# FFN input projection: a second Winograd block on k-tiles 4 and 5, operand sums built partly by accumulating DMA, and rescheduled activation sums

A Trainium2 kernel in Tile, reviewed for correctness before it was run.

## The reference

~~~python
import math
import jax, jax.numpy as jnp
from jax import lax
import numpy as np
D_MODEL = 2048
BATCH = 1
SEQ = 256
DEPTH = 2
CHUNK = 64
HEAD_DIM = 128
A_Q_HEADS = 8
A_KV_HEADS = 2
A_WINDOW = 128
A_PREV_CHUNKS = A_WINDOW // CHUNK
B_HEADS = 4
B_QK_DIM = HEAD_DIM // 2
B_V_DIM = HEAD_DIM
B_QBLOCK = 128
C_HEADS = 4
C_PREV_CHUNKS = 8
REL_CLIP = 256
FFN_HIDDEN = int(math.ceil(8 * D_MODEL / 3 / 256)) * 256
ROPE_THETA = 10000.0
LN_EPS = 1e-5
DEEPNORM_ALPHA = (2 * DEPTH) ** 0.25
DEEPNORM_BETA = (8 * DEPTH) ** -0.25
NEG_INF = -1e30
A_Q_W = A_Q_HEADS * HEAD_DIM
A_KV_W = A_KV_HEADS * HEAD_DIM
B_QK_W = B_HEADS * 2 * B_QK_DIM
B_V_W = B_HEADS * B_V_DIM
C_W = C_HEADS * HEAD_DIM
IN_SPLITS = [A_Q_W, A_KV_W, A_KV_W, B_QK_W, B_QK_W, B_V_W, C_W, C_W, C_W]
V_SEGMENTS = (2, 5, 8)
IN_WIDTH = sum(IN_SPLITS)
IN_OFFSETS = [int(o) for o in np.cumsum(IN_SPLITS)[:-1]]
kernel_name = "hybrid_chunk_causal_gated_trunk"
def layer_norm(x, g, b):
    xf = x.astype(jnp.float32)
    mu = jnp.mean(xf, axis=-1, keepdims=True)
    var = jnp.mean(jnp.square(xf - mu), axis=-1, keepdims=True)
    y = (xf - mu) * lax.rsqrt(var + LN_EPS) * g.astype(jnp.float32) + b.astype(jnp.float32)
    return y.astype(x.dtype)
def rope_tables(seq, dim):
    pos = jnp.arange(seq, dtype=jnp.float32)
    inv = 1.0 / (ROPE_THETA ** (jnp.arange(0, dim, 2, dtype=jnp.float32) / dim))
    ang = pos[:, None] * inv[None, :]
    ang = jnp.concatenate([ang, ang], axis=-1)
    return jnp.cos(ang), jnp.sin(ang)
def apply_rope(t, cos, sin):
    half = t.shape[-1] // 2
    t1, t2 = t[..., :half], t[..., half:]
    rot = jnp.concatenate([-t2, t1], axis=-1)
    return t * cos.astype(t.dtype) + rot * sin.astype(t.dtype)
def to_heads(t, h):
    b, s, _ = t.shape
    return t.reshape(b, s, h, -1).transpose(0, 2, 1, 3)
def from_heads(t):
    b, h, s, d = t.shape
    return t.transpose(0, 2, 1, 3).reshape(b, s, h * d)
def band_gather(t, n_prev):
    b, h, s, d = t.shape
    nc = s // CHUNK
    tc = t.reshape(b, h, nc, CHUNK, d)
    tp = jnp.pad(tc, ((0, 0), (0, 0), (n_prev, 0), (0, 0), (0, 0)))
    band = jnp.stack([tp[:, :, i:i + nc] for i in range(n_prev + 1)], axis=3)
    return band.reshape(b, h, nc, (n_prev + 1) * CHUNK, d)
def band_valid(nc, n_prev):
    src = jnp.arange(nc)[:, None] + jnp.arange(n_prev + 1)[None, :] - n_prev
    return jnp.repeat(src >= 0, CHUNK, axis=1)
def window_sink_gqa(q, k, v, sinks):
    b, hq, s, d = q.shape
    hkv = k.shape[1]
    g = hq // hkv
    nc = s // CHUNK
    qc = q.reshape(b, hkv, g, nc, CHUNK, d)
    kb = band_gather(k, A_PREV_CHUNKS)
    vb = band_gather(v, A_PREV_CHUNKS)
    sc = jnp.einsum('bkgcqd,bkcjd->bkgcqj', qc, kb).astype(jnp.float32) * (d ** -0.5)
    valid = band_valid(nc, A_PREV_CHUNKS)
    sc = jnp.where(valid[:, None, :], sc, NEG_INF)
    sink = jnp.broadcast_to(sinks.astype(jnp.float32).reshape(1, hkv, g, 1, 1, 1), sc.shape[:-1] + (1,))
    p = jax.nn.softmax(jnp.concatenate([sc, sink], axis=-1), axis=-1)[..., :-1]
    o = jnp.einsum('bkgcqj,bkcjd->bkgcqd', p.astype(v.dtype), vb)
    return o.reshape(b, hq, s, d)
def diff_attention(q, k, v, lam, sub_g, lam_init):
    b, h, _, s, dq = q.shape
    dv = v.shape[-1]
    nb = s // B_QBLOCK
    qb = jnp.moveaxis(q.reshape(b, h, 2, nb, B_QBLOCK, dq), 3, 0)
    kchunk = jnp.arange(s) // CHUNK
    scale = dq ** -0.5
    def block(args):
        qi, bi = args
        qchunk = (bi * B_QBLOCK + jnp.arange(B_QBLOCK)) // CHUNK
        mask = kchunk[None, :] <= qchunk[:, None]
        sc = jnp.einsum('bhmqd,bhmkd->bhmqk', qi, k).astype(jnp.float32) * scale
        p = jax.nn.softmax(jnp.where(mask, sc, NEG_INF), axis=-1)
        a = p[:, :, 0] - lam * p[:, :, 1]
        return jnp.einsum('bhqk,bhkd->bhqd', a.astype(v.dtype), v)
    o = lax.map(block, (qb, jnp.arange(nb)))
    o = jnp.moveaxis(o, 0, 2).reshape(b, h, s, dv)
    of = o.astype(jnp.float32)
    of = of * lax.rsqrt(jnp.mean(jnp.square(of), axis=-1, keepdims=True) + LN_EPS)
    of = of * sub_g.astype(jnp.float32) * (1.0 - lam_init)
    return of.astype(v.dtype)
def chunk_relbias_attention(q, k, v, rel_bias):
    b, h, s, d = q.shape
    nc = s // CHUNK
    j = (C_PREV_CHUNKS + 1) * CHUNK
    qc = q.reshape(b, h, nc, CHUNK, d)
    kb = band_gather(k, C_PREV_CHUNKS)
    vb = band_gather(v, C_PREV_CHUNKS)
    dist = C_PREV_CHUNKS * CHUNK + jnp.arange(CHUNK)[:, None] - jnp.arange(j)[None, :]
    idx = jnp.clip(dist, -REL_CLIP, REL_CLIP) + REL_CLIP
    bias = rel_bias.astype(jnp.float32)[:, idx]
    sc = jnp.einsum('bhcqd,bhcjd->bhcqj', qc, kb).astype(jnp.float32) * (d ** -0.5) + bias[None, :, None]
    valid = band_valid(nc, C_PREV_CHUNKS)
    sc = jnp.where(valid[:, None, :], sc, NEG_INF)
    p = jax.nn.softmax(sc, axis=-1)
    o = jnp.einsum('bhcqj,bhcjd->bhcqd', p.astype(v.dtype), vb)
    return o.reshape(b, h, s, d)
def setup_inputs(seed: int = 0) -> dict:
    key = jax.random.key(seed)
    ks = jax.random.split(key, 24)
    f32 = jnp.float32
    col_scale = jnp.concatenate([
        jnp.full((w,), DEEPNORM_BETA if i in V_SEGMENTS else 1.0, f32) for i, w in enumerate(IN_SPLITS)])
    nrm = lambda k, shape: jax.random.normal(k, shape, f32)
    return {
        "x": nrm(ks[0], (BATCH, SEQ, D_MODEL)),
        "w_in": nrm(ks[1], (DEPTH, D_MODEL, IN_WIDTH)) * (D_MODEL ** -0.5) * col_scale,
        "sinks": nrm(ks[2], (DEPTH, A_Q_HEADS)) * 0.5,
        "lambda_q1": nrm(ks[3], (DEPTH, B_QK_DIM)) * 0.1,
        "lambda_k1": nrm(ks[4], (DEPTH, B_QK_DIM)) * 0.1,
        "lambda_q2": nrm(ks[5], (DEPTH, B_QK_DIM)) * 0.1,
        "lambda_k2": nrm(ks[6], (DEPTH, B_QK_DIM)) * 0.1,
        "diff_norm_g": 1.0 + 0.02 * nrm(ks[7], (DEPTH, B_V_DIM)),
        "rel_bias": nrm(ks[8], (DEPTH, C_HEADS, 2 * REL_CLIP + 1)) * 0.1,
        "w_br_a": nrm(ks[9], (DEPTH, A_Q_W, D_MODEL)) * (A_Q_W ** -0.5),
        "w_br_b": nrm(ks[10], (DEPTH, B_V_W, D_MODEL)) * (B_V_W ** -0.5),
        "w_br_c": nrm(ks[11], (DEPTH, C_W, D_MODEL)) * (C_W ** -0.5),
        "w_gate": nrm(ks[12], (DEPTH, D_MODEL, 3 * D_MODEL)) * (D_MODEL ** -0.5),
        "b_gate": nrm(ks[13], (DEPTH, 3 * D_MODEL)) * 0.02,
        "w_out": nrm(ks[14], (DEPTH, D_MODEL, D_MODEL)) * (D_MODEL ** -0.5) * DEEPNORM_BETA,
        "ln1_g": 1.0 + 0.02 * nrm(ks[15], (DEPTH, D_MODEL)),
        "ln1_b": 0.02 * nrm(ks[16], (DEPTH, D_MODEL)),
        "w_ffn_in": nrm(ks[17], (DEPTH, D_MODEL, 2 * FFN_HIDDEN)) * (D_MODEL ** -0.5),
        "w_ffn_out": nrm(ks[18], (DEPTH, FFN_HIDDEN, D_MODEL)) * (FFN_HIDDEN ** -0.5) * DEEPNORM_BETA,
        "ln2_g": 1.0 + 0.02 * nrm(ks[19], (DEPTH, D_MODEL)),
        "ln2_b": 0.02 * nrm(ks[20], (DEPTH, D_MODEL)),
    }
def reference(x, w_in, sinks, lambda_q1, lambda_k1, lambda_q2, lambda_k2, diff_norm_g, rel_bias,
              w_br_a, w_br_b, w_br_c, w_gate, b_gate, w_out, ln1_g, ln1_b,
              w_ffn_in, w_ffn_out, ln2_g, ln2_b):
    b, s, _ = x.shape
    cos_a, sin_a = rope_tables(s, HEAD_DIM)
    cos_b, sin_b = rope_tables(s, B_QK_DIM)
    for l in range(DEPTH):
        h = x @ w_in[l]
        aq, ak, av, bq, bk, bv, cq, ck, cv = jnp.split(h, IN_OFFSETS, axis=-1)
        aq = apply_rope(to_heads(aq, A_Q_HEADS), cos_a, sin_a)
        ak = apply_rope(to_heads(ak, A_KV_HEADS), cos_a, sin_a)
        ya = from_heads(window_sink_gqa(aq, ak, to_heads(av, A_KV_HEADS), sinks[l]))
        bq = apply_rope(bq.reshape(b, s, B_HEADS, 2, B_QK_DIM).transpose(0, 2, 3, 1, 4), cos_b, sin_b)
        bk = apply_rope(bk.reshape(b, s, B_HEADS, 2, B_QK_DIM).transpose(0, 2, 3, 1, 4), cos_b, sin_b)
        lam_init = 0.8 - 0.6 * math.exp(-0.3 * l)
        lam = (jnp.exp(jnp.sum(lambda_q1[l].astype(jnp.float32) * lambda_k1[l].astype(jnp.float32)))
               - jnp.exp(jnp.sum(lambda_q2[l].astype(jnp.float32) * lambda_k2[l].astype(jnp.float32)))
               + lam_init)
        yb = from_heads(diff_attention(bq, bk, to_heads(bv, B_HEADS), lam, diff_norm_g[l], lam_init))
        yc = from_heads(chunk_relbias_attention(to_heads(cq, C_HEADS), to_heads(ck, C_HEADS),
                                                to_heads(cv, C_HEADS), rel_bias[l]))
        ga, gb, gc = jnp.split(jax.nn.sigmoid(x @ w_gate[l] + b_gate[l]), 3, axis=-1)
        mix = ga * (ya @ w_br_a[l]) + gb * (yb @ w_br_b[l]) + gc * (yc @ w_br_c[l])
        x = layer_norm(DEEPNORM_ALPHA * x + mix @ w_out[l], ln1_g[l], ln1_b[l])
        f_gate, f_up = jnp.split(x @ w_ffn_in[l], 2, axis=-1)
        x = layer_norm(DEEPNORM_ALPHA * x + (jax.nn.silu(f_gate) * f_up) @ w_ffn_out[l], ln2_g[l], ln2_b[l])
    return x
_drawn_inputs = setup_inputs
def setup_inputs(seed=0):
    import zlib
    import numpy as np
    out = dict(_drawn_inputs(seed))
    spreads = {}
    factors = {'sinks': 62.178,
     'lambda_q1': 3.452,
     'lambda_k1': 3.622,
     'lambda_q2': 4.016,
     'diff_norm_g': 8.0,
     'rel_bias': 42.672,
     'b_gate': 8.0}
    for name, (base, spread) in spreads.items():
        noise = np.random.default_rng([zlib.crc32(name.encode()), seed]).standard_normal(out[name].shape)
        drawn = base * np.exp(spread * noise) if base else spread * noise
        out[name] = __import__('jax').numpy.asarray(drawn.astype(out[name].dtype))
    for name, factor in factors.items():
        out[name] = (out[name] * factor).astype(out[name].dtype)
    return out
~~~

## The kernel before

This version passed the check below.

~~~python
import math
from contextlib import ExitStack
import concourse.bass as bass
import concourse.tile as tile
from concourse import mybir
from concourse.masks import make_identity
from concourse._compat import with_exitstack
F32 = mybir.dt.float32
F32R = mybir.dt.float32r
AF = mybir.ActivationFunctionType
ALU = mybir.AluOpType
AX = mybir.AxisListType
P = 128
D = 2048
SEQ = 256
NT = SEQ // P
DEPTH = 2
NCH = 4
CW = 512
FFN = 5632
NFC = FFN // CW
AQ = 8
NHB, NHC = 4, 4
ALPHA = (2 * DEPTH) ** 0.25
EPS = 1e-5
NEG = -1e30
UK = 2
@with_exitstack
def trunk_kernel(ctx: ExitStack, tc: tile.TileContext, x, w_in, sinks, lq1, lk1, lq2, lk2, diff_g,
                 rel_bias, w_br_a, w_br_b, w_br_c, w_gate, b_gate, w_out, ln1_g, ln1_b,
                 w_ffn_in, w_ffn_out, ln2_g, ln2_b, cos_a, sin_a, cos_b, sin_b, out):
    nc = tc.nc
    PS = bass.MemoryType.PSUM
    const = ctx.enter_context(tc.tile_pool(name="const", bufs=1))
    wpool = ctx.enter_context(tc.tile_pool(name="w", bufs=1))
    act = ctx.enter_context(tc.tile_pool(name="act", bufs=1))
    scr = ctx.enter_context(tc.tile_pool(name="scr", bufs=1))
    psA = ctx.enter_context(tc.tile_pool(name="psA", bufs=4, space=PS))
    psX = ctx.enter_context(tc.tile_pool(name="psX", bufs=4, space=PS))
    def split(h, l, src, scale=None):
        if scale is None:
            nc.scalar.copy(h, src)
            nc.vector.tensor_sub(l, src, h.bitcast(F32))
        else:
            nc.scalar.activation(h, src, AF.Copy, scale=scale)
            nc.vector.scalar_tensor_tensor(out=l, in0=src, scalar=scale, in1=h.bitcast(F32),
                                           op0=ALU.mult, op1=ALU.subtract)
    def block(src, k0, c0):
        return src[k0 * P:(k0 + UK) * P, c0:c0 + CW].rearrange("(k p) n -> p k n", p=P)
    def load_raw(src, k0, c0):
        raw = wpool.tile([P, UK, CW], F32, tag="raw", name="raw", bufs=5)
        nc.sync.dma_start(raw, block(src, k0, c0))
        return raw
    def split_unit(raw):
        h = wpool.tile([P, UK, CW], F32R, tag="wh", name="wh", bufs=6)
        l = wpool.tile([P, UK, CW], F32R, tag="wl", name="wl", bufs=6)
        nc.scalar.copy(h, raw)
        nc.vector.tensor_sub(l, raw, h.bitcast(F32))
        return h, l
    def load_unit(src, k0, c0):
        return split_unit(load_raw(src, k0, c0))
    side = []
    def pump():
        while side:
            try:
                return next(side[0])
            except StopIteration:
                side.pop(0)
    def drain():
        while side:
            pump()
    def gemm(src, kw0, nk, c0, lhs, tail=0):
        acc = [psA.tile([P, CW], F32, tag="acc", name="acc") for _ in range(NT)]
        def mm3(t, kt, w, j):
            (wh, wl), (ah, al) = w, lhs(kt, t)
            nc.tensor.matmul(acc[t], ah, wh[:, j, :], start=kt == 0, stop=False)
            nc.tensor.matmul(acc[t], ah, wl[:, j, :], start=False, stop=False)
            nc.tensor.matmul(acc[t], al, wh[:, j, :], start=False, stop=kt == nk - 1)
        for k in range(0, nk - tail, UK):
            lhs(k, 0)
            w = load_unit(src, kw0 + k, c0)
            for j in range(UK):
                for t in range(NT):
                    mm3(t, k + j, w, j)
            pump()
        ws = [(k, load_unit(src, kw0 + k, c0)) for k in range(nk - tail, nk, UK)]
        for t in range(NT):
            for k, w in ws:
                for j in range(UK):
                    mm3(t, k + j, w, j)
        return acc
    def tmp(name):
        return scr.tile([P, CW], F32, tag="tmp", name=name, bufs=6)
    def aux(name):
        return psX.tile([P, CW], F32, tag="aux", name=name)
    def bcast(vec, c0, name):
        t = scr.tile([P, CW], F32, tag="bc", name=name, bufs=4)
        nc.gpsimd.dma_start(t, vec[c0:c0 + CW].partition_broadcast(P))
        return t
    def transpose4(src, name):
        pt = aux(name)
        pv = pt.rearrange("p (a b) -> p a b", a=4)
        for i in range(4):
            nc.tensor.transpose(pv[:, i, :], src[:, i * P:(i + 1) * P], ident)
        return pv
    ident = const.tile([P, P], F32, name="ident")
    make_identity(nc, ident)
    xh = [[None] * NT for _ in range(NCH)]
    xl = [[None] * NT for _ in range(NCH)]
    def set_x(c, t, src):
        pv = transpose4(src, "xTp")
        xh[c][t] = act.tile([P, 4, P], F32R, tag=f"xh{c}{t}", name=f"xh{c}{t}")
        xl[c][t] = act.tile([P, 4, P], F32R, tag=f"xl{c}{t}", name=f"xl{c}{t}")
        split(xh[c][t], xl[c][t], pv)
    def x_lhs(kt, t):
        c = kt // 4
        if xh[c][t] is None:
            x0 = [tmp("x0") for _ in range(NT)]
            for u in range(NT):
                nc.sync.dma_start(x0[u], x[0, u * P:(u + 1) * P, c * CW:(c + 1) * CW])
            for u in range(NT):
                set_x(c, u, x0[u])
        return xh[c][t][:, kt % 4, :], xl[c][t][:, kt % 4, :]
    mask_a = const.tile([P, 3 * P], F32, name="mask_a")
    mask_b = const.tile([P, 3 * P], F32, name="mask_b")
    for m in (mask_a, mask_b):
        nc.gpsimd.memset(m, 0.0)
        nc.gpsimd.memset(m[0:64, 64:128], NEG)
        nc.gpsimd.memset(m[0:64, 320:384], NEG)
    nc.gpsimd.memset(mask_a[64:128, 128:192], NEG)
    mhalf = const.tile([P, 1], F32, name="mhalf")
    nc.gpsimd.memset(mhalf, -0.5)
    xdram = None
    for layer in range(DEPTH):
        lam_init = 0.8 - 0.6 * math.exp(-0.3 * layer)
        def head_slots(reg, i0, n):
            ts = [act.tile([P, CW], F32, tag=f"{reg}{i0 + i}", name=f"{reg}{i0 + i}") for i in range(n // 2)]
            return [t[:, j * SEQ:(j + 1) * SEQ] for t in ts for j in range(2)]
        def rope(src, cos, sin, nh, hd):
            half = hd // 2
            w = nh * hd
            sv = src.rearrange("p (h d) -> p h d", d=hd)
            m1, m2 = tmp("rope1"), tmp("rope2")
            a = m1[:, :w].rearrange("p (h d) -> p h d", d=hd)
            b = m2[:, :w].rearrange("p (h d) -> p h d", d=hd)
            nc.vector.tensor_mul(a, sv, cos.unsqueeze(1).broadcast_to([P, nh, hd]))
            nc.vector.tensor_mul(b[:, :, :half], sv[:, :, half:],
                                 sin[:, :half].unsqueeze(1).broadcast_to([P, nh, half]))
            nc.vector.tensor_mul(b[:, :, half:], sv[:, :, :half],
                                 sin[:, half:].unsqueeze(1).broadcast_to([P, nh, half]))
            nc.vector.tensor_add(m1[:, :w], m1[:, :w], m2[:, :w])
            return m1
        def qk_heads(acc, ncols, slots, kind):
            rs = []
            for t in range(NT):
                src = acc[t][:, :ncols]
                if kind == "a":
                    r = rope(src, ca[:, t, :], sa[:, t, :], ncols // P, P)
                elif kind == "b":
                    r = rope(src, cb[:, t, :], sb[:, t, :], ncols // 64, 64)
                else:
                    r = tmp("qk")
                    nc.scalar.copy(r[:, :ncols], src)
                rs.append(r)
            def heads():
                for t, r in enumerate(rs):
                    yield
                    pt = aux("qkT")
                    for i in range(ncols // P):
                        nc.tensor.transpose(pt[:, i * P:(i + 1) * P], r[:, i * P:(i + 1) * P], ident)
                    for i, s in enumerate(slots):
                        nc.scalar.copy(s[:, t * P:(t + 1) * P], pt[:, i * P:(i + 1) * P])
                yield
            side.append(heads())
        def v_heads(acc, col0, slots):
            for i, s in enumerate(slots):
                for t in range(NT):
                    nc.scalar.copy(s[:, t * P:(t + 1) * P], acc[t][:, col0 + i * P:col0 + (i + 1) * P])
        wi = w_in[layer]
        def exps(qs, ks, scale, bias, sk=None):
            att = scr.tile([P, 2, 2, 3 * P], F32, tag="att", name="att", bufs=2)
            e, pT = att[:, 0], att[:, 1].rearrange("p m (j k) -> p m j k", j=3)
            for m in range(2):
                ps = aux("s")
                nc.tensor.matmul(ps[:, 0:P], qs[m][:, 0:P], ks[m][:, 0:P], start=True, stop=True)
                nc.tensor.matmul(ps[:, P:3 * P], qs[m][:, P:SEQ], ks[m], start=True, stop=True)
                nc.vector.scalar_tensor_tensor(out=e[:, m, :], in0=ps[:, 0:3 * P], scalar=scale, in1=bias[m],
                                               op0=ALU.mult, op1=ALU.add)
            seg = [e[:, :, 0:P], e[:, :, P:3 * P]]
            nm = scr.tile([P, NT, 2], F32, tag="nm", name="nm", bufs=4)
            for t in range(NT):
                nc.vector.tensor_reduce(nm[:, t, :], seg[t], AX.X, ALU.max, negate=True)
            if sk is not None:
                nc.vector.tensor_tensor(nm, nm, nsink[:, sk].unsqueeze(1).broadcast_to([P, NT, 2]), ALU.min)
            sm = scr.tile([P, NT, 2], F32, tag="sm", name="sm", bufs=4)
            for t in range(NT):
                for m in range(2):
                    nc.scalar.activation(seg[t][:, m, :], seg[t][:, m, :], AF.Exp, bias=nm[:, t, m:m + 1],
                                         accum_out=sm[:, t, m:m + 1])
            if sk is not None:
                es = scr.tile([P, NT, 2], F32, tag="es", name="es", bufs=4)
                nc.vector.tensor_add(es, nm, sink[:, sk].unsqueeze(1).broadcast_to([P, NT, 2]))
                nc.scalar.activation(es, es, AF.Exp)
                nc.vector.tensor_add(sm, sm, es)
            rs = scr.tile([P, NT, 2], F32, tag="rc", name="rc", bufs=4)
            nc.vector.reciprocal(rs, sm)
            return seg, rs, pT
        def wait(n):
            for _ in range(n):
                yield
        def transposed(seg, pT, n):
            for m in range(n):
                a = aux("pTp")
                nc.tensor.transpose(a[:, 0:P], seg[0][:, m, :], ident)
                for j in range(2):
                    nc.tensor.transpose(a[:, (1 + j) * P:(2 + j) * P], seg[1][:, m, j * P:(j + 1) * P], ident)
                nc.scalar.copy(pT[:, m, :, :], a[:, 0:3 * P].rearrange("p (j k) -> p j k", j=3))
        def pv_heads(seg, rs, pT, vs, yh, yl, i0):
            for t in range(NT):
                nc.vector.tensor_mul(seg[t], seg[t], rs[:, t, :].unsqueeze(2).broadcast_to([P, 2, P * (t + 1)]))
            yield from wait(3)
            transposed(seg, pT, 2)
            yield
            py = aux("y")
            yv = py.rearrange("p (m q) -> p m q", m=2)
            for m in range(2):
                v = vs[m].rearrange("p (t d) -> p t d", t=NT)
                nc.tensor.matmul(yv[:, m, 0:P], v[:, 0, :], pT[:, m, 0, :], start=True, stop=True)
                nc.tensor.matmul(yv[:, m, P:SEQ], v[:, 0, :], pT[:, m, 1, :], start=True, stop=False)
                nc.tensor.matmul(yv[:, m, P:SEQ], v[:, 1, :], pT[:, m, 2, :], start=False, stop=True)
            split(yh[:, i0:i0 + 2, :], yl[:, i0:i0 + 2, :], yv)
            yield
        def attn_a(h0, aq, ak, av, yh, yl):
            kv = h0 // 4
            seg, rs, pT = exps([aq[h0], aq[h0 + 1]], [ak[kv]] * 2, P ** -0.5, [mask_a] * 2, slice(h0, h0 + 2))
            yield from pv_heads(seg, rs, pT, [av[kv]] * 2, yh, yl, h0 % 4)
        def attn_c(h0, cq, ck, cv, yh, yl):
            seg, rs, pT = exps([cq[h0], cq[h0 + 1]], [ck[h0], ck[h0 + 1]], P ** -0.5,
                           [relb[:, h0 + i, :] for i in range(2)])
            yield from pv_heads(seg, rs, pT, [cv[h0], cv[h0 + 1]], yh, yl, h0)
        def attn_b(h, bq, bk, bv, yh, yl):
            seg, rs, pT = exps([bq[h][0:64], bq[h][64:128]], [bk[h][0:64], bk[h][64:128]], 64 ** -0.5, [mask_b] * 2)
            nc.vector.tensor_scalar_mul(rs[:, :, 1], rs[:, :, 1], lam)
            for t in range(NT):
                nc.vector.tensor_scalar_mul(seg[t][:, 1, :], seg[t][:, 1, :], rs[:, t, 1:2])
                nc.vector.scalar_tensor_tensor(out=seg[t][:, 0, :], in0=seg[t][:, 0, :], scalar=rs[:, t, 0:1],
                                               in1=seg[t][:, 1, :], op0=ALU.mult, op1=ALU.subtract)
            yield from wait(3)
            transposed(seg, pT, 1)
            yield
            po = aux("o")
            ov = po[:, :SEQ].rearrange("p (t d) -> p t d", t=NT)
            v = bv[h].rearrange("p (t d) -> p t d", t=NT)
            nc.tensor.matmul(ov[:, 0, :], pT[:, 0, 0, :], v[:, 0, :], start=True, stop=True)
            nc.tensor.matmul(ov[:, 1, :], pT[:, 0, 1, :], v[:, 0, :], start=True, stop=False)
            nc.tensor.matmul(ov[:, 1, :], pT[:, 0, 2, :], v[:, 1, :], start=False, stop=True)
            ss = scr.tile([P, NT], F32, tag="ss", name="ss", bufs=4)
            o = tmp("osb")[:, :SEQ].rearrange("p (t d) -> p t d", t=NT)
            for t in range(NT):
                nc.scalar.activation(o[:, t, :], ov[:, t, :], AF.Square, accum_out=ss[:, t:t + 1])
            nc.vector.tensor_scalar(out=ss, in0=ss, scalar1=1.0 / P, scalar2=EPS, op0=ALU.mult, op1=ALU.add)
            rstd = scr.tile([P, NT], F32, tag="ors", name="ors", bufs=4)
            nc.gpsimd.tensor_tensor(rstd, ss, mhalf.broadcast_to([P, NT]), ALU.pow)
            for t in range(NT):
                nc.vector.tensor_scalar_mul(o[:, t, :], ov[:, t, :], rstd[:, t:t + 1])
            yield from wait(3)
            pt = aux("oT")
            for t in range(NT):
                nc.tensor.transpose(pt[:, t * P:(t + 1) * P], o[:, t, :], ident)
            split(yh[:, h, :], yl[:, h, :], pt[:, :SEQ], scale=gcol)
            yield
        def ychunk(i):
            return (act.tile([P, 4, SEQ], F32R, tag=f"rh{i}", name=f"rh{i}"),
                    act.tile([P, 4, SEQ], F32R, tag=f"rl{i}", name=f"rl{i}"))
        aq, ak, av = head_slots("fa", 0, 8), head_slots("fa", 4, 2), head_slots("fa", 5, 2)
        acc = gemm(wi, 0, 16, 1024, x_lhs)
        if layer == 0:
            ca = const.tile([P, NT, P], F32, name="ca")
            sa = const.tile([P, NT, P], F32, name="sa")
            cb = const.tile([P, NT, 64], F32, name="cb")
            sb = const.tile([P, NT, 64], F32, name="sb")
            for dst, src in ((ca, cos_a), (sa, sin_a), (cb, cos_b), (sb, sin_b)):
                nc.sync.dma_start(dst, src.rearrange("(t p) d -> p t d", p=P))
        sink = const.tile([P, AQ], F32, tag="sink", name="sink")
        nc.sync.dma_start(sink, sinks[layer].partition_broadcast(P))
        nsink = const.tile([P, AQ], F32, tag="nsink", name="nsink")
        nc.vector.tensor_scalar_mul(nsink, sink, -1.0)
        lv = const.tile([P, 4, 64], F32, tag="lv", name="lv")
        for i, v in enumerate((lq1, lk1, lq2, lk2)):
            nc.sync.dma_start(lv[:, i, :], v[layer].partition_broadcast(P))
        lp = const.tile([P, 2, 64], F32, tag="lp", name="lp")
        nc.vector.tensor_mul(lp, lv[:, 0::2, :], lv[:, 1::2, :])
        ls = const.tile([P, 2], F32, tag="ls", name="ls")
        nc.vector.tensor_reduce(ls, lp, AX.X, ALU.add)
        le = const.tile([P, 2], F32, tag="le", name="le")
        nc.scalar.activation(le, ls, AF.Exp)
        lam = const.tile([P, 1], F32, tag="lam", name="lam")
        nc.vector.tensor_sub(lam, le[:, 0:1], le[:, 1:2])
        nc.vector.tensor_scalar_add(lam, lam, lam_init)
        gcol = const.tile([P, 1], F32, tag="gcol", name="gcol")
        nc.sync.dma_start(gcol, diff_g[layer].rearrange("(p o) -> p o", o=1))
        nc.vector.tensor_scalar_mul(gcol, gcol, 1.0 - lam_init)
        relb = const.tile([P, NHC, 3 * P], F32, tag="relb", name="relb")
        for h in range(NHC):
            raw = tmp("hank")[:, :SEQ]
            row = rel_bias[layer, h]
            nc.sync.dma_start(raw, bass.AP(row.tensor, row.offset + 129, [[1, P], [1, SEQ]]))
            nc.vector.tensor_add(relb[:, h, 0:P], raw[:, 0:P][:, ::-1], mask_b[:, 0:P])
            nc.vector.tensor_add(relb[:, h, P:3 * P], raw[:, ::-1], mask_b[:, P:3 * P])
        qk_heads(acc, 256, ak, "a")
        v_heads(acc, 256, av)
        acc = gemm(wi, 0, 16, 0, x_lhs)
        qk_heads(acc, 512, aq[0:4], "a")
        y0 = ychunk(0)
        for h0 in (0, 2):
            side.append(attn_a(h0, aq, ak, av, *y0))
        acc = gemm(wi, 0, 16, 512, x_lhs)
        qk_heads(acc, 512, aq[4:8], "a")
        y1 = ychunk(1)
        for h0 in (4, 6):
            side.append(attn_a(h0, aq, ak, av, *y1))
        bk, bq, bv = head_slots("fb", 0, 4), head_slots("fb", 2, 4), head_slots("fb", 4, 4)
        qk_heads(gemm(wi, 0, 16, 2048, x_lhs), 512, bk, "b")
        v_heads(gemm(wi, 0, 16, 2560, x_lhs), 0, bv)
        drain()
        qk_heads(gemm(wi, 0, 16, 1536, x_lhs), 512, bq, "b")
        y2 = ychunk(2)
        for h in range(NHB):
            side.append(attn_b(h, bq, bk, bv, *y2))
        ck, cv, cq = head_slots("fa", 0, 4), head_slots("fa", 2, 4), head_slots("fa", 4, 4)
        qk_heads(gemm(wi, 0, 16, 3584, x_lhs), 512, ck, "c")
        v_heads(gemm(wi, 0, 16, 4096, x_lhs), 0, cv)
        qk_heads(gemm(wi, 0, 16, 3072, x_lhs), 512, cq, "c")
        y3 = ychunk(3)
        for h0 in (0, 2):
            side.append(attn_c(h0, cq, ck, cv, *y3))
        ys = [y0, y1, y2, y3]
        mix = [[None] * NT for _ in range(NCH)]
        mixT = [None] * NCH
        for b, (wbr, nk, y0i) in enumerate(((w_br_a, 8, 0), (w_br_b, 4, 2), (w_br_c, 4, 3))):
            def y_lhs(kt, t, y0i=y0i):
                yh, yl = ys[y0i + kt // 4]
                return yh[:, kt % 4, t * P:(t + 1) * P], yl[:, kt % 4, t * P:(t + 1) * P]
            for c in range(NCH):
                bg = bcast(b_gate[layer], b * D + c * CW, "bg")
                acc = gemm(w_gate[layer], 0, 16, b * D + c * CW, x_lhs)
                gs = []
                for t in range(NT):
                    g = tmp("gate")
                    nc.vector.tensor_add(g, acc[t], bg)
                    nc.scalar.activation(g, g, AF.Sigmoid)
                    gs.append(g)
                if b == 0 and c == 0:
                    drain()
                acc = gemm(wbr[layer], 0, nk, c * CW, y_lhs)
                for t in range(NT):
                    if b == 0:
                        mix[c][t] = act.tile([P, CW], F32, tag=f"fb{c * NT + t}", name=f"mix{c}{t}")
                        nc.vector.tensor_mul(mix[c][t], gs[t], acc[t])
                    else:
                        nc.vector.tensor_mul(gs[t], gs[t], acc[t])
                        nc.vector.tensor_add(mix[c][t], mix[c][t], gs[t])
                if b == 2:
                    mixT[c] = ychunk(c)
                    for t in range(NT):
                        pv = transpose4(mix[c][t], "mixTp")
                        s = slice(t * P, (t + 1) * P)
                        split(mixT[c][0][:, :, s], mixT[c][1][:, :, s], pv)
        def new_stats():
            return [scr.tile([P, NCH, 6], F32, tag="bst", name="bst", bufs=4) for _ in range(NT)]
        def norm_params(gv, bv_):
            def load(v, c, i):
                if i < 6:
                    t = act.tile([P, CW], F32, tag=f"fa{i}", name="lnp")
                else:
                    t = scr.tile([P, CW], F32, tag="bc", name="lnp", bufs=4)
                nc.gpsimd.dma_start(t, v[c * CW:(c + 1) * CW].partition_broadcast(P))
                return t
            return [(load(gv, c, 2 * c), load(bv_, c, 2 * c + 1)) for c in range(NCH)]
        def layer_norm(t, r, stats, params, finish):
            mv = scr.tile([P, 2], F32, tag="mv", name="mv", bufs=4)
            nc.vector.bn_aggr(mv, stats[t])
            rstd = scr.tile([P, 1], F32, tag="rstd", name="rstd", bufs=4)
            nc.vector.tensor_scalar_add(rstd, mv[:, 1:2], EPS)
            nc.gpsimd.tensor_tensor(rstd, rstd, mhalf, ALU.pow)
            for c in range(NCH):
                g, bb = params[c]
                nc.vector.scalar_tensor_tensor(out=r[c][t], in0=r[c][t], scalar=mv[:, 0:1], in1=g,
                                               op0=ALU.subtract, op1=ALU.mult)
                nc.vector.scalar_tensor_tensor(out=r[c][t], in0=r[c][t], scalar=rstd, in1=bb,
                                               op0=ALU.mult, op1=ALU.add)
                finish(c, t)
        def r_lhs(tiles):
            def f(kt, t):
                a, b = tiles[kt // 4]
                return a[:, kt % 4, t * P:(t + 1) * P], b[:, kt % 4, t * P:(t + 1) * P]
            return f
        r = [[None] * NT for _ in range(NCH)]
        stats = new_stats()
        lnp = norm_params(ln1_g[layer], ln1_b[layer])
        for c in range(NCH):
            xs = []
            for t in range(NT):
                xt = tmp("xres")
                s = x[0] if layer == 0 else xdram
                nc.gpsimd.dma_start(xt, s[t * P:(t + 1) * P, c * CW:(c + 1) * CW])
                xs.append(xt)
            acc = gemm(w_out[layer], 0, 16, c * CW, r_lhs(mixT), tail=8 if c == NCH - 1 else 0)
            for t in range(NT):
                r[c][t] = act.tile([P, CW], F32, tag=f"fb{c * NT + t}", name=f"r{c}{t}")
                nc.vector.scalar_tensor_tensor(out=r[c][t], in0=xs[t], scalar=ALPHA, in1=acc[t],
                                               op0=ALU.mult, op1=ALU.add)
                nc.vector.bn_stats(stats[t][:, c, :], r[c][t])
                if c == NCH - 1:
                    layer_norm(t, r, stats, lnp, lambda c, t: set_x(c, t, r[c][t]))
        if layer < DEPTH - 1:
            xdram = nc.dram_tensor(f"x_res{layer}", [SEQ, D], F32).ap()
            def finish(c, t):
                nc.gpsimd.dma_start(xdram[t * P:(t + 1) * P, c * CW:(c + 1) * CW], r[c][t])
                set_x(c, t, r[c][t])
        else:
            def finish(c, t):
                nc.sync.dma_start(out[0, t * P:(t + 1) * P, c * CW:(c + 1) * CW], r[c][t])
        sums = {}
        turn = [0]
        def sum_tile(i, name):
            if i < 6:
                return act.tile([P, 4, P], F32R, tag=f"fa{i}", name=name)
            if i < 8:
                i -= 6
                if i == 0:
                    sums["pair"] = const.tile([P, 2, 4, P], F32R, tag="relb", name=name)
                return sums["pair"][:, i]
            return scr.tile([P, 4, P], F32R, tag="bc", name=name, bufs=4)
        def x_sums():
            for c in range(NCH):
                z = []
                for t in range(NT):
                    v = tmp("z").rearrange("p (k q) -> p k q", k=4)
                    nc.vector.tensor_add(v, xh[c][t].bitcast(F32), xl[c][t].bitcast(F32))
                    z.append(v)
                if c:
                    nc.vector.tensor_sub(z[0], z[0], z[1])
                    parts = [z[0]]
                    i = 2 + 2 * c
                else:
                    a11, a12, a21, a22 = (v[:, j:j + 2, :] for v in z for j in (0, 2))
                    p, q = (tmp("zs").rearrange("p (k q) -> p k q", k=4) for _ in range(2))
                    s1, s2, s3, s4 = p[:, 0:2], p[:, 2:4], q[:, 0:2], q[:, 2:4]
                    nc.vector.tensor_sub(s1, a21, a22)
                    nc.vector.tensor_sub(s3, a11, a21)
                    nc.vector.tensor_sub(s2, a11, s1)
                    nc.vector.tensor_sub(s4, a12, s2)
                    parts = [p, q]
                    i = 0
                yield
                got = []
                for v in parts:
                    h, l = sum_tile(i, "sh"), sum_tile(i + 1, "sl")
                    i += 2
                    split(h, l, v)
                    got.append((h, l))
                sums[c] = got
                yield
        def pair_gemm(src, n1, n2):
            bank = {}
            for k in ("p3", "p7", "q5", "q4"):
                bank[k] = psA.tile([P, CW], F32, tag="acc", name=k)
            for k in ("p1", "p6", "p2"):
                bank[k] = psX.tile([P, CW], F32, tag="aux", name=k)
            todo = dict(p1=2, p2=14, p3=14, p6=2, p7=2, q4=14, q5=14)
            begun = set()
            def prod(k, lhs, w):
                for j in range(UK):
                    (ah, al), (wh, wl) = lhs(j), w
                    nc.tensor.matmul(bank[k], ah, wh[:, j, :], start=k not in begun, stop=False)
                    begun.add(k)
                    nc.tensor.matmul(bank[k], ah, wl[:, j, :], start=False, stop=False)
                    todo[k] -= 1
                    nc.tensor.matmul(bank[k], al, wh[:, j, :], start=False, stop=todo[k] == 0)
            def part(h, l, j0):
                return lambda j: (h[:, j0 + j, :], l[:, j0 + j, :])
            k1, k2 = 0, 2
            A = [[part(xh[0][t], xl[0][t], j) for j in (0, 2)] for t in range(NT)]
            s1, s2, s3, s4 = [part(h, l, j) for h, l in sums[0] for j in (0, 2)]
            def four(i, c0):
                cp, j0 = 1 + i // 2, i % 2 * 2
                X = [(xh[cp][t], xl[cp][t]) for t in range(NT)]
                ks = (("q5", X[1]), ("p3", sums[cp][0])) if c0 == n2 else (("p2", X[0]), ("q4", X[1]))
                w = load_unit(src, 4 * cp + j0, c0)
                for k, (h, l) in ks:
                    prod(k, part(h, l, j0), w)
            turn[0] ^= 1
            T = act.tile([P, UK, CW], F32, tag=("rh3", "rl3")[turn[0]], name="hub")
            nc.sync.dma_start(T, block(src, k1, n2))
            b22 = load_raw(src, k2, n2)
            u0 = scr.tile([P, UK, CW], F32, tag="att", name="u0", bufs=2)
            nc.vector.tensor_add(u0, T, b22)
            four(0, n2)
            prod("p7", s3, split_unit(u0))
            prod("p3", s4, split_unit(b22))
            b11 = load_raw(src, k1, n1)
            nc.vector.tensor_add(T, T, b11)
            nc.vector.tensor_add(u0, u0, b11)
            four(1, n2)
            prod("p1", A[0][0], split_unit(b11))
            four(2, n2)
            prod("q5", s1, split_unit(T))
            four(3, n2)
            prod("p6", s2, split_unit(u0))
            b21 = load_raw(src, k2, n1)
            nc.vector.tensor_add(u0, u0, b21)
            four(4, n2)
            four(5, n2)
            prod("p2", A[0][1], split_unit(b21))
            four(0, n1)
            prod("q4", A[1][1], split_unit(u0))
            for i in range(1, 6):
                four(i, n1)
            p1, v, y, c22 = tmp("p1"), tmp("v"), tmp("y"), tmp("c22")
            nc.scalar.copy(p1, bank["p1"])
            nc.vector.tensor_sub(v, bank["p6"], p1)
            nc.vector.tensor_sub(y, bank["p7"], v)
            nc.vector.tensor_add(v, bank["q5"], v)
            nc.vector.tensor_sub(c22, v, bank["p7"])
            nc.vector.tensor_add(v, bank["p3"], v)
            nc.vector.tensor_add(p1, bank["p2"], p1)
            nc.vector.tensor_add(y, bank["q4"], y)
            return [p1, y], [v, c22]
        groups = [range(0, 3), range(3, 6), range(6, 9), range(9, NFC)]
        stats = new_stats()
        side.append(x_sums())
        for gi, grp in enumerate(groups):
            hid = []
            for f in grp:
                sg = []
                if f == 0:
                    accg = gemm(w_ffn_in[layer], 0, 16, f * CW, x_lhs)
                else:
                    drain()
                    accg, accu = pair_gemm(w_ffn_in[layer], f * CW, FFN + f * CW)
                for t in range(NT):
                    s = tmp("sig")
                    nc.scalar.activation(s, accg[t], AF.Sigmoid)
                    nc.vector.tensor_mul(s, s, accg[t])
                    sg.append(s)
                if f == 0:
                    accu = gemm(w_ffn_in[layer], 0, 16, FFN + f * CW, x_lhs)
                hc = ychunk(len(hid))
                for t in range(NT):
                    nc.vector.tensor_mul(sg[t], sg[t], accu[t])
                    pv = transpose4(sg[t], "hidTp")
                    s = slice(t * P, (t + 1) * P)
                    split(hc[0][:, :, s], hc[1][:, :, s], pv)
                hid.append(hc)
            last = gi == len(groups) - 1
            if last:
                lnp = norm_params(ln2_g[layer], ln2_b[layer])
            for c in range(NCH):
                acc = gemm(w_ffn_out[layer], 4 * grp[0], 4 * len(grp), c * CW, r_lhs(hid),
                           tail=8 if last and c == NCH - 1 else 0)
                for t in range(NT):
                    if gi == 0:
                        nc.vector.scalar_tensor_tensor(out=r[c][t], in0=r[c][t], scalar=ALPHA, in1=acc[t],
                                                       op0=ALU.mult, op1=ALU.add)
                    else:
                        nc.vector.tensor_add(r[c][t], r[c][t], acc[t])
                    if last:
                        nc.vector.bn_stats(stats[t][:, c, :], r[c][t])
                        if c == NCH - 1:
                            layer_norm(t, r, stats, lnp, finish)
_INS = ['x', 'w_in', 'sinks', 'lambda_q1', 'lambda_k1', 'lambda_q2', 'lambda_k2', 'diff_norm_g', 'rel_bias',
        'w_br_a', 'w_br_b', 'w_br_c', 'w_gate', 'b_gate', 'w_out', 'ln1_g', 'ln1_b',
        'w_ffn_in', 'w_ffn_out', 'ln2_g', 'ln2_b']
_OUTS = [((1, SEQ, D), 'float32')]
def _rope_tables(dim):
    import numpy as np
    f = np.float32
    pos = np.arange(SEQ, dtype=f)
    inv = f(1.0) / (f(10000.0) ** (np.arange(0, dim, 2, dtype=f) / f(dim)))
    ang = pos[:, None] * inv[None, :]
    cos, sin = np.cos(ang), np.sin(ang)
    return (np.concatenate([cos, cos], -1).astype(f), np.concatenate([-sin, sin], -1).astype(f))
def kernel(**inputs):
    import numpy as _np
    import concourse.bacc as _bacc
    import concourse.tile as _tile
    from concourse import mybir as _mybir
    from concourse.bass_utils import run_bass_kernel_spmd as _run
    nc = _bacc.Bacc("TRN2", target_bir_lowering=False, num_devices=1)
    arrays, args = {}, []
    data = [(name, _np.ascontiguousarray(inputs[name])) for name in _INS]
    for name, dim in (("rope_a", P), ("rope_b", 64)):
        cos, sin = _rope_tables(dim)
        data += [(name + "_cos", cos), (name + "_sin", sin)]
    for name, a in data:
        arrays[f"in_{name}_dram"] = a
        args.append(nc.dram_tensor(f"in_{name}_dram", a.shape, _mybir.dt.from_np(a.dtype), kind="ExternalInput").ap())
    for i, (shape, dtype) in enumerate(_OUTS):
        dt = _mybir.dt.from_np(_np.dtype(dtype))
        args.append(nc.dram_tensor(f"out_{i}_dram", shape, dt, kind="ExternalOutput").ap())
    with _tile.TileContext(nc) as tc:
        trunk_kernel(tc, *args)
    r = _run(nc, [arrays], core_ids=[0])
    got = tuple(r.results[0][f"out_{i}_dram"] for i in range(len(_OUTS)))
    return got[0]
~~~

## The change

The paired FFN-in product already uses a seven-product Winograd scheme on k-tiles 0–3. This change applies the same scheme to k-tiles 4 and 5, folding its products into the same seven PSUM banks, so one more k-tile pair costs seven multiplications instead of eight. Two weight sums are now formed by GpSimd DMAs that add into an SBUF tile, which takes two adds off the Vector engine. The activation sums are produced in smaller steps, starting two pump turns later, and `split_unit` learns to split a one-tile unit.

~~~diff
--- before.py
+++ after.py
@@ -53,10 +53,11 @@
         return raw
     def split_unit(raw):
         h = wpool.tile([P, UK, CW], F32R, tag="wh", name="wh", bufs=6)
         l = wpool.tile([P, UK, CW], F32R, tag="wl", name="wl", bufs=6)
-        nc.scalar.copy(h, raw)
-        nc.vector.tensor_sub(l, raw, h.bitcast(F32))
+        n = raw.shape[1]
+        nc.scalar.copy(h[:, 0:n], raw)
+        nc.vector.tensor_sub(l[:, 0:n], raw, h[:, 0:n].bitcast(F32))
         return h, l
     def load_unit(src, k0, c0):
         return split_unit(load_raw(src, k0, c0))
     side = []
@@ -422,102 +423,128 @@
             def finish(c, t):
                 nc.sync.dma_start(out[0, t * P:(t + 1) * P, c * CW:(c + 1) * CW], r[c][t])
         sums = {}
         turn = [0]
-        def sum_tile(i, name):
-            if i < 6:
-                return act.tile([P, 4, P], F32R, tag=f"fa{i}", name=name)
-            if i < 8:
-                i -= 6
-                if i == 0:
-                    sums["pair"] = const.tile([P, 2, 4, P], F32R, tag="relb", name=name)
-                return sums["pair"][:, i]
-            return scr.tile([P, 4, P], F32R, tag="bc", name=name, bufs=4)
-        def x_sums():
+        def sum_tiles():
+            pair = const.tile([P, 2, 4, P], F32R, tag="relb", name="sums")
+            for i in range(6):
+                yield act.tile([P, 4, P], F32R, tag=f"fa{i}", name="sums")
+            for i in range(2):
+                yield pair[:, i]
+            while True:
+                yield scr.tile([P, 4, P], F32R, tag="bc", name="sums", bufs=4)
+        def x_sums(delay):
+            yield from wait(delay)
+            tiles = sum_tiles()
             for c in range(NCH):
                 z = []
                 for t in range(NT):
                     v = tmp("z").rearrange("p (k q) -> p k q", k=4)
                     nc.vector.tensor_add(v, xh[c][t].bitcast(F32), xl[c][t].bitcast(F32))
                     z.append(v)
-                if c:
-                    nc.vector.tensor_sub(z[0], z[0], z[1])
-                    parts = [z[0]]
-                    i = 2 + 2 * c
-                else:
-                    a11, a12, a21, a22 = (v[:, j:j + 2, :] for v in z for j in (0, 2))
-                    p, q = (tmp("zs").rearrange("p (k q) -> p k q", k=4) for _ in range(2))
-                    s1, s2, s3, s4 = p[:, 0:2], p[:, 2:4], q[:, 0:2], q[:, 2:4]
+                yield
+                n = (2, 1, 0, 0)[c]
+                if n:
+                    a11, a12, a21, a22 = (v[:, j:j + n, :] for v in z for j in (0, n))
+                    p = tmp("zs").rearrange("p (k q) -> p k q", k=4)
+                    q = tmp("zs").rearrange("p (k q) -> p k q", k=4) if n == 2 else p[:, 2:4]
+                    s1, s2, s3, s4 = p[:, 0:n], p[:, n:2 * n], q[:, 0:n], q[:, n:2 * n]
                     nc.vector.tensor_sub(s1, a21, a22)
                     nc.vector.tensor_sub(s3, a11, a21)
                     nc.vector.tensor_sub(s2, a11, s1)
+                    yield
                     nc.vector.tensor_sub(s4, a12, s2)
-                    parts = [p, q]
-                    i = 0
-                yield
+                    parts = [p, q] if n == 2 else [p]
+                else:
+                    nc.vector.tensor_sub(z[0], z[0], z[1])
+                    parts = [z[0]]
                 got = []
                 for v in parts:
-                    h, l = sum_tile(i, "sh"), sum_tile(i + 1, "sl")
-                    i += 2
+                    h, l = next(tiles), next(tiles)
                     split(h, l, v)
                     got.append((h, l))
+                    yield
+                if n == 1:
+                    nc.vector.tensor_sub(z[0][:, 2:4], z[0][:, 2:4], z[1][:, 2:4])
+                    hl = next(tiles)
+                    split(hl[:, 0:2], hl[:, 2:4], z[0][:, 2:4])
+                    got.append((hl[:, 0:2], hl[:, 2:4]))
+                    yield
                 sums[c] = got
-                yield
         def pair_gemm(src, n1, n2):
             bank = {}
             for k in ("p3", "p7", "q5", "q4"):
                 bank[k] = psA.tile([P, CW], F32, tag="acc", name=k)
             for k in ("p1", "p6", "p2"):
                 bank[k] = psX.tile([P, CW], F32, tag="aux", name=k)
-            todo = dict(p1=2, p2=14, p3=14, p6=2, p7=2, q4=14, q5=14)
+            todo = dict(p1=3, p2=13, p3=13, p6=3, p7=3, q4=13, q5=13)
             begun = set()
-            def prod(k, lhs, w):
-                for j in range(UK):
-                    (ah, al), (wh, wl) = lhs(j), w
+            def prod(k, lhs, w, js=range(UK)):
+                for i, j in enumerate(js):
+                    (ah, al), (wh, wl) = lhs(i), w
                     nc.tensor.matmul(bank[k], ah, wh[:, j, :], start=k not in begun, stop=False)
                     begun.add(k)
                     nc.tensor.matmul(bank[k], ah, wl[:, j, :], start=False, stop=False)
                     todo[k] -= 1
                     nc.tensor.matmul(bank[k], al, wh[:, j, :], start=False, stop=todo[k] == 0)
             def part(h, l, j0):
                 return lambda j: (h[:, j0 + j, :], l[:, j0 + j, :])
             k1, k2 = 0, 2
-            A = [[part(xh[0][t], xl[0][t], j) for j in (0, 2)] for t in range(NT)]
+            a11, a12, a22 = (part(xh[0][t], xl[0][t], j) for t, j in ((0, 0), (0, 2), (1, 2)))
             s1, s2, s3, s4 = [part(h, l, j) for h, l in sums[0] for j in (0, 2)]
-            def four(i, c0):
-                cp, j0 = 1 + i // 2, i % 2 * 2
-                X = [(xh[cp][t], xl[cp][t]) for t in range(NT)]
-                ks = (("q5", X[1]), ("p3", sums[cp][0])) if c0 == n2 else (("p2", X[0]), ("q4", X[1]))
-                w = load_unit(src, 4 * cp + j0, c0)
-                for k, (h, l) in ks:
-                    prod(k, part(h, l, j0), w)
+            b11, b12, b22_ = (part(xh[1][t], xl[1][t], j) for t, j in ((0, 0), (0, 1), (1, 1)))
+            h1, h2, h3, h4 = [part(*sums[1][0], j) for j in range(4)]
+            def four(kt, c0):
+                cp, j0 = kt // 4, kt % 4
+                X = [part(xh[cp][t], xl[cp][t], j0) for t in range(NT)]
+                d = part(*sums[cp][-1], j0 if cp > 1 else 0)
+                ks = (("q5", X[1]), ("p3", d)) if c0 == n2 else (("p2", X[0]), ("q4", X[1]))
+                w = load_unit(src, kt, c0)
+                for k, a in ks:
+                    prod(k, a, w)
             turn[0] ^= 1
-            T = act.tile([P, UK, CW], F32, tag=("rh3", "rl3")[turn[0]], name="hub")
-            nc.sync.dma_start(T, block(src, k1, n2))
-            b22 = load_raw(src, k2, n2)
-            u0 = scr.tile([P, UK, CW], F32, tag="att", name="u0", bufs=2)
-            nc.vector.tensor_add(u0, T, b22)
-            four(0, n2)
+            u0 = act.tile([P, UK, CW], F32, tag=("rh3", "rl3")[turn[0]], name="u0")
+            nc.sync.dma_start(u0, block(src, k1, n2))
+            nc.gpsimd.dma_start(u0, block(src, k2, n2), accum_op=ALU.add)
+            four(6, n2)
+            hub = load_raw(src, k1, n2)
+            w11 = load_raw(src, k1, n1)
+            w22 = load_raw(src, k2, n2)
+            u = scr.tile([P, UK, CW], F32, tag="att", name="u", bufs=2)
+            nc.vector.tensor_add(hub, hub, w11)
+            prod("p1", a11, split_unit(w11))
+            nc.vector.tensor_add(u, hub, w22)
+            prod("q5", s1, split_unit(hub))
+            prod("p3", s4, split_unit(w22))
+            prod("p6", s2, split_unit(u))
+            nc.gpsimd.dma_start(u, block(src, k2, n1), accum_op=ALU.add)
+            four(8, n2)
             prod("p7", s3, split_unit(u0))
-            prod("p3", s4, split_unit(b22))
-            b11 = load_raw(src, k1, n1)
-            nc.vector.tensor_add(T, T, b11)
-            nc.vector.tensor_add(u0, u0, b11)
-            four(1, n2)
-            prod("p1", A[0][0], split_unit(b11))
-            four(2, n2)
-            prod("q5", s1, split_unit(T))
-            four(3, n2)
-            prod("p6", s2, split_unit(u0))
-            b21 = load_raw(src, k2, n1)
-            nc.vector.tensor_add(u0, u0, b21)
-            four(4, n2)
-            four(5, n2)
-            prod("p2", A[0][1], split_unit(b21))
-            four(0, n1)
-            prod("q4", A[1][1], split_unit(u0))
-            for i in range(1, 6):
-                four(i, n1)
+            four(10, n2)
+            w2 = load_raw(src, 4, n2)
+            w1 = load_raw(src, 4, n1)
+            e = scr.tile([P, 3, CW], F32, tag="att", name="u", bufs=2)
+            nc.vector.tensor_add(e[:, 0], w2[:, 0], w1[:, 0])
+            nc.vector.tensor_add(w2[:, 0], w2[:, 0], w2[:, 1])
+            w = split_unit(w2)
+            prod("p7", h3, w, (0,))
+            prod("p3", h4, w, (1,))
+            nc.vector.tensor_add(e[:, 1], e[:, 0], w2[:, 1])
+            w = split_unit(w1)
+            prod("p1", b11, w, (0,))
+            prod("p2", b12, w, (1,))
+            nc.vector.tensor_add(e[:, 2], e[:, 1], w1[:, 1])
+            four(12, n2)
+            w = split_unit(e[:, 0:2])
+            prod("q5", h1, w, (0,))
+            prod("p6", h2, w, (1,))
+            prod("p2", a12, load_unit(src, k2, n1))
+            four(14, n2)
+            w = split_unit(e[:, 2:3])
+            prod("q4", b22_, w, (0,))
+            prod("q4", a22, split_unit(u))
+            for kt in range(6, 16, 2):
+                four(kt, n1)
             p1, v, y, c22 = tmp("p1"), tmp("v"), tmp("y"), tmp("c22")
             nc.scalar.copy(p1, bank["p1"])
             nc.vector.tensor_sub(v, bank["p6"], p1)
             nc.vector.tensor_sub(y, bank["p7"], v)
@@ -528,9 +555,9 @@
             nc.vector.tensor_add(y, bank["q4"], y)
             return [p1, y], [v, c22]
         groups = [range(0, 3), range(3, 6), range(6, 9), range(9, NFC)]
         stats = new_stats()
-        side.append(x_sums())
+        side.append(x_sums(2))
         for gi, grp in enumerate(groups):
             hid = []
             for f in grp:
                 sg = []
~~~

## The check

The check is the build for the chip, then a run in the instruction-level simulator with its race detector on. The run must end, and the outputs must be finite and agree with the reference within bounds. The ways it can end:

A. it passes
B. a data race: two accesses to the same memory (SBUF, PSUM or DRAM) that nothing orders, a PSUM bank conflict among them
C. a semaphore race: a wait that different increments can meet, or an increment or clear that is not ordered with a wait and can change what the wait sees
D. deadlock or hang: instructions wait on each other for ever, whether the build finds the cycle, the simulator stops, or the run times out
E. NaN or inf turns up in an output or on the way
F. wrong values: finite, but they differ from the reference by more than the check allows
G. a read of memory that was never written or still holds another tile's data, or an access out of bounds
H. the build refuses the kernel: no space, an operand or instruction that the hardware rules do not allow, or a check of the builder such as low-precision accumulation
I. the chip stops the program with an error

## The review, before the run

**Algebra (highest risk).** The scheme uses s1=a21−a22, s2=a11−s1, s3=a11−a21 and s4=a12−s2. The output c12 = p3+q5+p6−p1 reduces to a11·b12+a12·b22 because s1+s2=a11. The outputs c22 and c21 also reduce correctly, using s2−s3=a22.

First block:
- `hub` becomes b12+b11 and feeds q5 with s1.
- `u` becomes hub+b22 and feeds p6 with s2. It then gains b21 and feeds q4 with a22.
- `u0` is b12+b22 and feeds p7 with s3.

Second block, where `w2` holds (b12, b22) and `w1` holds (b11, b21):
- `e[:, 0]` reads `w2[:, 0]` before that half is overwritten with b12+b22.
- `e[:, 1]` adds the untouched `w2[:, 1]`, and `e[:, 2]` adds `w1[:, 1]`.
- The pairings h3/p7, h4/p3, h1/q5, h2/p6, b11/p1, b12/p2 and b22_/q4 are all right.

`prod` indexes the left side by `i` and the weight by `j`, so `js=(1,)` takes lhs(0) against weight half 1. That is what is wanted.

**Accumulation counts.** p1, p6 and p7 each get 2+1=3 k-tiles. p2, p3, q4 and q5 each get 2+1 plus five `four` calls of two tiles, which is 13. These match `todo`, so `stop` falls on the last matmul of each bank. `begun` gives one `start` per bank, and each product owns a whole bank. PSUM use is four `acc` and three `aux`, leaving one `aux` for transposes, as before.

**x_sums.** With n=1, the slices p[0:1], p[1:2], p[2:3] and p[3:4] are s1 to s4, and all are written before `split`. The kt 6–7 difference is stored as (hl[:,0:2], hl[:,2:4]). `four(6)` reads it at offset 0 through `sums[cp][-1]`, while cp 2 and 3 use `j0`. The generator has 2+4+4+2+2=14 yields, and the two f=0 gemms give 16 pumps. `drain()` follows anyway, so every `sums[c]` exists before the first `pair_gemm`.

**Slots.**
- While `x_sums` runs, `tmp` peaks at z0, z1, p, sig0 and sig1, five of six.
- Sum tiles number 11: six `fa`, two halves of `relb`, three `bc`.
- `bc` now holds three sums, and `norm_params` adds two, so five tiles want four slots. The last one waits for the final `four(14, n2)`, which is earlier in code. This is a stall, not a cycle.
- `att` holds `u` and `e`. `e` is 3·512=1536 floats, exactly the tag's existing size. The next pair's `u` waits on splits earlier in code.
- `raw` holds at most hub, w11, w22 plus one, against five slots.
- `rh3`/`rl3` alternate and are unused by `hid`, whose groups have at most three chunks.

**Accumulating DMAs (least trusted place).** `nc.gpsimd.dma_start(u0, block(src, k2, n2), accum_op=ALU.add)` follows a sync-queue write of the same tile. The Trainium skill's "DMA: Bandwidth & Descriptors" says an accumulate is a read-modify-write that must wait for the earlier DMA's semaphore. Both DMAs write `u0`, so Tile sees a write-after-write and makes the wait, and the split waits on the accumulate. For `u`, the accumulate comes after the DVE write and after the ACT and DVE reads in `split_unit(u)`, so it is ordered by WAW and WAR. The second split of `u` is ordered by RAW. The same page ties accumulate to GpSimd-issued DMA, which this is. It is fp32 to fp32 without a cast, and no destination element repeats.

**Partial writes.** `split_unit(e[:, 2:3])` writes only half 0 of `wh`/`wl`, and `prod(..., (0,))` reads only half 0. `e[:, 0:2]` is complete when it is split. No unwritten bytes are read.

**Numerics.** The three-term high/low split is unchanged. The extra block adds sums of at most four weights, the same as the existing block, so error grows little.

**GpSimd queue order.** The accumulates depend on earlier loads, the Vector add into `u` and splits. The ln2 parameter loads come after the last pair in code. No loop of waits was found.

Chances: A 0.86, B 0.03, C 0.01, D 0.03, E 0.01, F 0.02, G 0.01, H 0.03, I 0.00.

Forecast: A

## The result

The version passed the check. It also gave the right result on a Trainium2 chip.

## Which parts matter

Each of these was run through the same check:

- the change without its part at lines 57 to 58 (from `nc.scalar.copy(h, raw)`) of the kernel before: was refused by the build ("AssertionError: tensor_copy free size mismatch: AP[0] has 1024 elements per partition, AP[1] has 512 elements per partition /   line 629, in kernel: trunk_kernel(tc, *args) /   line 567, in trunk_kernel: accg, accu = pair_gemm(w_ffn_in[layer], f * CW, FFN + f * CW)")

## Why

The algebra holds because the second block follows the same scheme as the first and ends in the same banks. For k-tiles 4 and 5, `e[:, 0]` is b12+b11, `e[:, 1]` adds b22 and `e[:, 2]` adds b21. They meet `h1` in q5, `h2` in p6 and `b22_` in q4. Expanding the combining lines gives the four wanted products, for example p7−p6+p1+q4 = a21·b11 + a22·b21.

Order matters in two in-place sums:
- `nc.vector.tensor_add(e[:, 0], w2[:, 0], w1[:, 0])` stands before `nc.vector.tensor_add(w2[:, 0], w2[:, 0], w2[:, 1])`. Swapped, `e[:, 0]` would hold b11+b12+b22 and the values would be wrong (not run).
- `nc.vector.tensor_add(hub, hub, w11)` stands before `u` is formed from `hub`. Swapped, `u` would lack b11 (not run).

`prod` now calls `lhs(i)` and indexes the weight by `j`. With `lhs(j)`, the call `prod("p2", b12, w, (1,))` would take k-tile 6 of x instead of k-tile 5 (not run).

Coverage is complete: k-tiles 0–3, then 4–5, then five calls of `four` for 6–15 on each of n2 and n1. The counts close. p1, p6 and p7 take 2+1 = 3 k-tiles. p2, p3, q4 and q5 take 2+1+10 = 13. Both match `todo`, so each bank has its stop on the last matmul; `begun` gives it one start.

The one-tile split is the part that a run tests. Without the lines using `raw.shape[1]`, the build refused the kernel because one side had 1024 elements per partition and the other 512. Only `split_unit(e[:, 2:3])` passes 512 elements. With the lines in, the second half of that `wh`/`wl` pair stays unwritten. `prod("q4", b22_, w, (0,))` reads only half 0. The default `js` would have read the unwritten half (not run).

The accumulating DMAs each have an ordered predecessor. The first adds into `u0` after the sync-queue load of the same tile, and Tile orders the two writes. The second adds into `u` after `split_unit(u)` has read it and after the Vector add has written it. Had it come before that split, b21 would have entered p6 (not run). Both are fp32 to fp32, and both are issued from GpSimd, as an accumulating DMA must be.

Slots close as follows:
- `u` and `e` take the two `att` slots. `e` needs 1536 floats, exactly the size of the attention tile. The next pair's `att` tiles wait on uses of `u` and `e` that stand earlier in code.
- `u0` needs 1024 floats, the size of `rh3` and `rl3`, and `hid` never has a fourth chunk.
- The sums take eleven tiles, three of them in `bc`. The two ln2 tiles that also use `bc` make five for four slots. The holders' last reads lie in the last `pair_gemm`, before `norm_params` in code, so the waiter comes after the holder.

`x_sums` yields 14 times, and `sums[3]` is stored on the fifteenth resume. The two f=0 gemms pump 16 times, and `drain()` stands before the first pair.

The evidence does not settle the individual weight of the other parts. Only the `split_unit` part was left out in a run. The counts, the DMA order and the slot argument rest on reading, together with the pass and the right result on the chip.

## On a chip

A simulator pass alone leaves open whether each accumulating DMA's read and later write of `u0` and `u` is held apart from other accesses on silicon; the Trainium skill's "DMA: Bandwidth & Descriptors" says that another DMA's write landing in between is lost. Here the version also gave the right result on a Trainium2 chip, which supports the ordering read from the code but does not prove it for every timing.

## The review in hindsight

The forecast was right. The steps that support it were the check of the algebra and of the operand pairings, the counts of 3 and 13 against `todo`, and the ordering of the two accumulating DMAs through `u0` and `u`. The "Partial writes" paragraph also found the place that the left-out run points to: `split_unit(e[:, 2:3])` fills only half 0, and only half 0 is read.

One detail is inaccurate. On the `bc` tag the review says "The last one waits for the final `four(14, n2)`". The first `bc` sum tile is the low half of the difference for k-tiles 8–11, because the high half takes the second half of `relb`. Its last read is in `four(10, n2)` of the last pair. With slots taken from a free pool, that release is enough. The conclusion stands either way, since both calls precede `norm_params` in code.

## What to carry to other kernels

When a fast matrix scheme is extended to more k-tiles, expand every output, check the order of in-place operand sums, and recount the products per bank against the stop counter. When a helper starts to take smaller operands, check that it slices its destination to the operand's size and that readers touch only the written part; here the build refused the kernel without that slicing. For a DMA that accumulates, find the earlier writer and reader of the same bytes and what makes the DMA wait for each.
